# A change to a kernel

A Trainium2 kernel in raw Bass. Each change is traced through the code before it is run; then its result is given, and at the end why.

## The inputs

From the reference program:

~~~python
D_MODEL = 1024
BATCH = 1
SEQ = 256
DEPTH = 1
HEAD_DIM = 64
H_SB = 6
H_MOBA = 5
H_DSA = 5
W_SB = H_SB * HEAD_DIM
W_MOBA = H_MOBA * HEAD_DIM
W_DSA = H_DSA * HEAD_DIM
MOBA_BLOCK = 256
MOBA_TOPK = 3
MOBA_Q_CHUNK = 64
DSA_TOPK_MAX = 256
IDX_HEADS = 8
IDX_DIM = 64
Q_BLOCK = 128
D_FF = -(-8 * D_MODEL // (3 * 256)) * 256
N_BRANCH = 3
D_IN = 3 * W_SB + 3 * W_MOBA + 3 * W_DSA + IDX_HEADS * IDX_DIM + IDX_DIM + IDX_HEADS + N_BRANCH * D_MODEL
RMS_EPS = 1e-6
NEG_BIG = -1e30
ALIBI_HEADS = H_MOBA + H_DSA
kernel_name = "hybrid_sb_moba_dsa_adaln_sandwich"
_drawn_inputs = setup_inputs
def setup_inputs(seed: int = 0) -> dict:
    key = jax.random.key(seed)
    ks = jax.random.split(key, 16)
    nrm = lambda k, shape, s: jax.random.normal(k, shape, jnp.float32) * s
    L, D = DEPTH, D_MODEL
    return {
        "x": nrm(ks[0], (BATCH, SEQ, D), 1.0),
        "c": nrm(ks[1], (BATCH, D), 1.0),
        "w_ada": nrm(ks[2], (L, D, 6 * D), 0.5 * D ** -0.5),
        "b_ada": nrm(ks[3], (L, 6 * D), 0.01),
        "g_pre_mix": 1.0 + nrm(ks[4], (L, D), 0.02),
        "g_post_mix": 1.0 + nrm(ks[5], (L, D), 0.02),
        "w_in": nrm(ks[6], (L, D, D_IN), D ** -0.5),
        "b_gate": nrm(ks[7], (L, N_BRANCH * D), 0.01),
        "w_proj_sb": nrm(ks[8], (L, W_SB, D), W_SB ** -0.5),
        "w_proj_moba": nrm(ks[9], (L, W_MOBA, D), W_MOBA ** -0.5),
        "w_proj_dsa": nrm(ks[10], (L, W_DSA, D), W_DSA ** -0.5),
        "w_o": nrm(ks[11], (L, D, D), D ** -0.5),
        "g_pre_ffn": 1.0 + nrm(ks[12], (L, D), 0.02),
        "g_post_ffn": 1.0 + nrm(ks[13], (L, D), 0.02),
        "w_up": nrm(ks[14], (L, D, 2 * D_FF), D ** -0.5),
        "w_down": nrm(ks[15], (L, D_FF, D), D_FF ** -0.5),
    }
def setup_inputs(seed=0):
    import zlib
    import numpy as np
    out = dict(_drawn_inputs(seed))
    spreads = {}
    factors = {'b_ada': 2.875,
     'g_pre_mix': 2.873,
     'g_post_mix': 8.0,
     'b_gate': 21.505,
     'g_pre_ffn': 22.579,
     'g_post_ffn': 33.176}
    for name, (base, spread) in spreads.items():
        noise = np.random.default_rng([zlib.crc32(name.encode()), seed]).standard_normal(out[name].shape)
        drawn = base * np.exp(spread * noise) if base else spread * noise
        out[name] = __import__('jax').numpy.asarray(drawn.astype(out[name].dtype))
    for name, factor in factors.items():
        out[name] = (out[name] * factor).astype(out[name].dtype)
    return out
~~~

## The kernel

This version passes the check below. Parts that the changes do not touch are left out, as marked.

~~~python
from contextlib import ExitStack
import concourse.bass as bass
from concourse import mybir
F32 = mybir.dt.float32
F32R = mybir.dt.float32r
ALU = mybir.AluOpType
ACT = mybir.ActivationFunctionType
AX_X = mybir.AxisListType.X
P = 128
D = 1024
KC = D // P
S = 256
TT = S // P
HD = 64
H_SB, H_MB, H_DS, H_IX = 6, 5, 5, 8
W_SB, W_MB, W_DS, W_IX = H_SB * HD, H_MB * HD, H_DS * HD, H_IX * HD
FF = 2816
# ... lines 18 to 25 left out
BANK = 512
sizes = [W_SB] * 3 + [W_MB] * 3 + [W_DS] * 3 + [W_IX, HD, H_IX, 3 * D]
# ... lines 28 to 31 left out
GATE_BLOCKS = 3 * D // BANK
# ... lines 33 to 37 left out
PROJ_COLS = 256
N_PROJ = D // PROJ_COLS
B_PROJ = N_MIX
B_WO = B_PROJ + N_PROJ
B_FFN = B_WO + 2
FSTEP = 2 * P
N_FFN = FF // FSTEP
FIRST_BLOCK, FIRST_UNIT = 4, 10
Q_COLS, CHUNK_COLS = W_IX + HD + H_IX, W_IX + HD + H_IX + 2 * W_MB
CHUNK_BASE = [W_IX, 0, Q_COLS, Q_COLS + W_MB - HD]
def mix_units():
    units = []
    def features(b, tile, cols, base=0):
        for n, c in enumerate(range(0, cols, P)):
            units.append((b, "features", base + c, min(P, cols - c), tile + n))
    def tokens(b, what, base, cols, dest):
        for t in range(TT):
            units.append((b, what, base, cols, (t, dest)))
    def keys(b, tq, tk, cols):
        features(b, tk, cols - HD)
        units.append((b, "last head", cols - HD, P, (tk + cols // P, tq + cols // P)))
    units.append((0, "index keys and weights", 0, HD + H_IX, T_KIX))
# ... lines 60 to 62 left out
    units.append((3, "last head", W_MB - HD, P, (T_QMB + W_MB // P, T_KMB + W_MB // P)))
# ... lines 64 to 70 left out
    for g in range(3 * D // P):
        units.append((11 + g // 4, "gate", g % 4 * P, P, g))
    return units
UNITS = mix_units()
N_UNITS = len(UNITS)
FIRST_GATE = N_UNITS - 3 * D // P
UNITS_DONE = [max(n for n, u in enumerate(UNITS) if u[0] == b) + 1 for b in range(N_MIX)]
PROJ_DONE = [N_UNITS + 2 * (i + 1) for i in range(N_PROJ)]
WO_DONE = [PROJ_DONE[-1] + 4, PROJ_DONE[-1] + 6]
BLOCK_DONE = UNITS_DONE + PROJ_DONE + WO_DONE
def y_done(t, n):
    return PROJ_DONE[-1] + 3 * t + 2 + n
O_CHUNK = {"mb": [3, 3, 4, 4, 7], "sb": [0, 0, 1, 1, 2, 2], "ds": [5, 5, 6, 6, 8]}
N_OCH = 9
FULL_OCH = 7
BRANCH_CHUNKS = {"sb": [0, 1, 2], "mb": [3, 4, 7], "ds": [5, 6, 8]}
HEADS = [("mb", h, T_QMB, T_KMB, V_MB) for h in range(H_MB)]
HEADS += [("sb", h, T_QSB, T_KSB, V_SB) for h in range(H_SB)]
HEADS += [("ds", h, T_QDS, T_KDS, V_DS) for h in range(H_DS)]
# ... lines 90 to 98 left out
for _n in range(N_HEADS):
    if (_n, _n + 1) in PAIRS:
        OUTPUT_AT[HEAD_START + HEAD_EVERY * (_n + 1) + 4] = (_n, _n + 1)
    elif (_n - 1, _n) not in PAIRS:
# ... lines 103 to 131 left out
PART_COLS = [2 * D, 2 * D, D]
# ... lines 133 to 148 left out
N_RAW = B_FFN - FIRST_BLOCK
LOADS = {b: 1 for b in range(B_FFN)}
LOADS.update({b: 7 for b in range(B_PROJ, B_WO)})
LOADS.update({b: 2 for b in KEY_BLOCKS})
LOADS.update({b: 0 for b in (B_WO, B_WO + 1)})
def raw_arrivals():
    count, out = [0, 0], {}
    for b in range(FIRST_BLOCK, B_FFN):
# ... lines 157 to 159 left out
RAW_ARRIVED, RAW_COUNT = raw_arrivals()
def decoder_layer(nc, x, c, w_ada, b_ada, g_pre_mix, g_post_mix, w_in, b_gate, w_proj_sb,
                  w_proj_moba, w_proj_dsa, w_o, g_pre_ffn, g_post_ffn, w_up, w_down, out):
    ctx = ExitStack()
    with ctx:
        def sb(name, shape, dt=F32, scope=ctx):
            return scope.enter_context(nc.sbuf_tensor(name, shape, dt))
        def sem(name):
            return ctx.enter_context(nc.semaphore(name))
        raw = [sb(f"raw{i}", [P, KC * BANK]) for i in range(2)]
        whi = [sb(f"whi{i}", [P, KC * BANK], F32R) for i in range(2)]
        wlo = [sb(f"wlo{i}", [P, KC * BANK], F32R) for i in range(2)]
        xt = sb("xt", [P, TT, D])
        hcut = sb("hcut", [P, KC, 2, S], F32R)
        hhi, hlo = hcut[:, :, 0, :], hcut[:, :, 1, :]
        xn = sb("xn", [P, TT, D])
        hx = xn[:, :, :].rearrange("p t (k n) -> p t k n", n=P)
        ada_part = [xn[:, t, :] for t in range(TT)]
        diag = [xn[:, t, D - P:D] for t in range(TT)]
        gpart, gsum = [xn[:, t, :] for t in range(TT)]
# ... lines 180 to 191 left out
        ones = sb("ones", [P, P], F32R)
        qscale = sb("qscale", [P, 6])
        mix = ExitStack()
        v = sb("v", [P, TT, D], scope=mix)
# ... lines 196 to 199 left out
        acc = sb("acc", [P, 2 * D], scope=mix)
# ... lines 201 to 215 left out
        squares0 = [acc[:, D * t:D * (t + 1)] for t in range(TT)]
# ... lines 217 to 222 left out
        sb("early_pad", [P, (TT + 3 * KC // 4 + N_OCH // 4) * D + (N_OCH % 4 + FULL_OCH) * S], scope=early)
        wo_early = sb("wo_early", [P, 2, D], F32R, scope=early)
# ... lines 225 to 230 left out
        gb = [None] + [sb(f"gb{g}", [P, D], scope=ffn) for g in (1, 2)]
        draw = [sb(f"draw{i}", [P, 2, D], scope=ffn) for i in range(2)]
        dhi = [sb(f"dhi{i}", [P, 2, D], F32R, scope=ffn) for i in range(2)]
        dlo = [sb(f"dlo{i}", [P, 2, D], F32R, scope=ffn) for i in range(2)]
# ... lines 235 to 240 left out
        bank = [psum[:, i, :] for i in range(8)]
        B_UNIT, B_Z, B_T, B_O, B_ADA = 0, 2, 4, 6, 7
        B_Y = ((6, 0), (4, 6))
        B_TURNED = (2, 4)
        B_UP = ((2, 3), (0, 1))
# ... lines 246 to 255 left out
        raw_in = [sem(f"raw_in{i}") for i in range(2)]
        down_in = [sem(f"down_in{i}") for i in range(2)]
# ... lines 258 to 260 left out
        w_hi, w_lo = sem("w_hi"), sem("w_lo")
        units = sem("units")
# ... lines 263 to 273 left out
        ones_set, gate_in, gate_bias_in, gate_done, gate_hi, gate_lo, gate_ready = (
            sem("ones_set"), sem("gate_in"), sem("gate_bias_in"), sem("gate_done"), sem("gate_hi"), sem("gate_lo"), sem("gate_ready"))
# ... lines 276 to 287 left out
        up_done, down_done, silu_done, f_ready, f_hi, f_lo = (sem("up_done"), sem("down_done"), sem("silu_done"),
                                                             sem("f_ready"), sem("f_hi"), sem("f_lo"))
        d_hi, d_lo, up_hi, up_lo = sem("d_hi"), sem("d_lo"), sem("up_hi"), sem("up_lo")
        gate_summed, u_summed = sem("gate_summed"), sem("u_summed")
# ... lines 292 to 296 left out
        up_dram = w_up.rearrange("l (k p) n -> p (l k) n", p=P)
        down_dram = w_down.rearrange("l (k p) n -> p (l k) n", p=P)
# ... lines 299 to 313 left out
        def block_view(buf, b):
            if b < N_MIX:
                n = MIX_BLOCKS[b][1]
                return buf[:, 0:KC * n].rearrange("p (k n) -> p k n", n=n)
            if b < B_WO:
                return buf[:, 0:N_OCH * PROJ_COLS].rearrange("p (k n) -> p k n", n=PROJ_COLS)
            if b < B_FFN:
                return buf[:, :].rearrange("p (k n) -> p k n", n=D)
            return buf[:, :].rearrange("p (k n) -> p k n", n=BANK)
        def block_parts(b):
# ... lines 324 to 326 left out
            if b < N_MIX or b >= B_FFN:
                return [(P, slice(2 * q, 2 * q + 2), every) for q in range(4)]
            if b < B_WO:
# ... lines 330 to 332 left out
        gain_dram = nc.dram_tensor("gains", (3, D), F32).ap()
        GAIN_COLUMNS = [None, slice(0, KC), slice(KC, 2 * KC)]
        def wo_hi(half, kk):
            if half and kk < 2:
                return wo_early[:, kk, :]
            return block_view(whi[(B_WO + half) % 2], B_WO)[:, kk, :]
        def hold(b):
            return BLOCK_DONE[b - 2] if b >= 2 else 0
        @block.sync
        def _(sp):
            sp.dma_start(ccol[:, :], c.rearrange("b (p k) -> p (b k)", k=KC)).then_inc(c_in, 16)
            for t in range(TT):
                sp.dma_start(xt[:, t, :], x_dram[:, t, :]).then_inc(x_in[t], 16)
            def load_ada(half):
                for p in range(KC // 2):
                    if half:
                        sp.wait_ge(gemv, p + 1)
                    for a in range(2):
                        cols = slice(D * a + BANK * half, D * a + BANK * (half + 1))
                        sp.dma_start(ada[:, 2 * p:2 * p + 2, a, :], ada_dram[:, 2 * p:2 * p + 2, cols]).then_inc(ada_in[4 * half + p], 16)
            def load_chunk(k):
                if k >= 6:
                    sp.wait_ge(w_hi, 2 * (k - 2))
                    sp.wait_ge(w_lo, 2 * (k - 2))
                view = chunk_view(raw, None, k)
                sp.dma_start(view[:, 0:Q_COLS], in_dram[:, k, O_QIX:O_QIX + Q_COLS]).then_inc(chunk_in[k], 16)
                heads = in_dram[:, k, O_QMB:O_QMB + 2 * W_MB].rearrange("p (a n) -> p a n", a=2)
                pairs, last = view[:, Q_COLS:CHUNK_COLS - P], view[:, CHUNK_COLS - P:CHUNK_COLS]
                sp.dma_start(pairs.rearrange("p (a n) -> p a n", a=2), heads[:, :, 0:W_MB - HD]).then_inc(chunk_in[k], 16)
                sp.dma_start(last.rearrange("p (a n) -> p a n", a=2), heads[:, :, W_MB - HD:W_MB]).then_inc(chunk_in[k], 16)
            def load(b):
                dst, arrived = raw[b % 2], raw_in[b % 2]
                if b < FIRST_BLOCK + 2:
                    sp.wait_ge(w_hi, (6, 2 * KC)[b - FIRST_BLOCK])
                    sp.wait_ge(w_lo, (6, 2 * KC)[b - FIRST_BLOCK])
                else:
                    sp.wait_ge(w_hi, 4 * (b - 1))
                    sp.wait_ge(w_lo, 4 * (b - 1))
                if b < N_MIX:
                    c0, n = MIX_BLOCKS[b]
                    if b in KEY_BLOCKS:
                        view = block_view(dst, b)
                        sp.dma_start(view[:, :, 0:n - HD], in_dram[:, :, c0 + HD:c0 + n]).then_inc(arrived, 16)
                        sp.dma_start(view[:, :, n - HD:n], in_dram[:, :, c0:c0 + HD]).then_inc(arrived, 16)
                    else:
                        sp.dma_start(block_view(dst, b), in_dram[:, :, c0:c0 + n]).then_inc(arrived, 16)
                elif b < B_WO:
                    c0 = PROJ_COLS * (b - B_PROJ)
                    view = block_view(dst, b)
                    cols = slice(c0, c0 + PROJ_COLS)
                    for w, k0, n, last in ((w_proj_sb, 0, 3, None), (w_proj_moba, 3, 2, 7), (w_proj_dsa, 5, 2, 8)):
                        sp.dma_start(view[:, k0:k0 + n, :],
                                     w[0, 0:n * P, cols].rearrange("(k p) n -> p k n", p=P)).then_inc(arrived, 16)
                        if last is not None:
                            for p0 in (0, HD):
                                sp.dma_start(view[p0:p0 + HD, last, :], w[0, n * P:n * P + HD, cols]).then_inc(arrived, 16)
                else:
                    k0 = 4 * (b - B_WO)
                    for kk in range(4):
                        sp.dma_start(block_view(dst, b)[:, kk, :], wo_dram[:, k0 + kk, :]).then_inc(wo_in[k0 + kk], 16)
            for k in range(KC):
                if k % 4 == 0:
                    load_ada(k // 4)
# ... lines 396 to 426 stand in the diff
                    sp.wait_ge(x_new, 4 + 2 * t + n + 1)
                    sp.dma_start(out_dram[:, t, cols], xt[:, t, cols]).then_inc(stored, 16)
            sp.wait_ge(stored, 16 * 2 * TT)
        @block.gpsimd
        def _(pool):
            pool.memset(ident[:, :], 0.0).then_inc(consts, 1)
            pool.wait_ge(consts, 1)
            pool.affine_select(out=ident[:, :], in_=ident[:, :], compare_op=ALU.not_equal, fill=1.0,
# ... lines 435 to 447 left out
            def load_part(n):
# ... lines 449 to 453 left out
                c0 = D * (2 * g + a)
                pool.dma_start(ada_part[n % 2], ada_dram[:, k, c0:c0 + D]).then_inc(part_in[n % 2], 16)
# ... lines 456 to 458 left out
            def load_gain(g):
                pool.wait_ge(gain_out[g], 16)
                pool.dma_start(gb[g][:, :], gain_dram[g:g + 1, :].to_broadcast([P, D])).then_inc(gain_in[g], 16)
# ... lines 462 to 490 left out
            def merge_lo(f):
                pool.wait_ge(m_hi, f + 1)
                pool.tensor_tensor(hlo[:, f, :], h32[:, f, :], hhi[:, f, :].bitcast(F32), ALU.subtract).then_inc(m_lo, 1)
# ... lines 494 to 504 left out
            pool.dma_start(gb[2][:, :], g_post_ffn[0:1, :].to_broadcast([P, D])).then_inc(gain_in[2], 16)
            pool.wait_ge(up_done, 4)
            pool.wait_ge(h_lo, 4)
            pool.memset(gsum, 0.0).then_inc(gate_done, 1)
            pool.wait_ge(gate_done, 1)
            pool.dma_start(gsum[0:1, :], b_ada[0:1, 5 * D:6 * D]).then_inc(gate_bias_in, 16)
            for k in range(KC):
                pool.wait_ge(gate_done, k + 1)
                pool.dma_start(gpart, ada_dram[:, k, 5 * D:6 * D]).then_inc(gate_in, 16)
        @block.scalar
        def _(act):
# ... lines 516 to 520 left out
            def cut_hi(b, q):
                if q == 0:
                    act.wait_ge(raw_in[b % 2], RAW_ARRIVED[b])
                    if b < FIRST_BLOCK + 2:
                        act.wait_ge(chunk_done, 3 * (b - FIRST_BLOCK + 1))
                    else:
                        act.wait_ge(units, hold(b))
                p, chunks, cols = block_parts(b)[q]
                act.activation(block_view(whi[b % 2], b)[0:p, chunks, cols], block_view(raw[b % 2], b)[0:p, chunks, cols],
                               ACT.Copy).then_inc(w_hi, 1)
            def cut_wo_hi(half, kk):
                act.wait_ge(wo_in[4 * half + kk], 16)
                if not half:
                    act.wait_ge(units, hold(B_WO))
                elif kk >= 2:
                    act.wait_ge(units, hold(B_WO + 1))
                act.activation(wo_hi(half, kk), block_view(raw[(B_WO + half) % 2], B_WO)[:, kk, :], ACT.Copy).then_inc(w_hi, 1)
# ... lines 538 to 551 left out
            def cut_h(t):
                tokens = slice(P * t, P * (t + 1))
                for half, ready in enumerate((h_act, h_dve)):
                    act.wait_ge(ready, t + 1)
                    act.activation(hhi[:, 4 * half:4 * half + 4, tokens], hx[:, t, 4 * half:4 * half + 4, :],
                                   ACT.Copy).then_inc(h_hi, 1)
            def keep_gain(g):
                act.wait_ge(gain_turned, g)
                act.activation(grow[g][:, :], bank[B_ADA][0:KC, 0:P], ACT.Copy).then_inc(grow_ready, 1)
            def take_unit(u):
                b, what, c0, n, dest = UNITS[u]
                src = first_place(u) if u < FIRST_UNIT else bank[B_UNIT + u % 2]
                act.wait_ge(units, 2 * (u // 2) + 2 if u < FIRST_UNIT else u + 1)
                if what == "index keys and weights":
                    act.activation(qk[0:HD, dest, :], src[0:HD, 0:S], ACT.Copy)
                    act.activation(qk[HD:2 * HD, dest, :], src[0:HD, 0:S], ACT.Copy)
                    ins = act.activation(wixt[HD:n, :], src[HD:n, 0:S], ACT.Copy)
                elif what == "features":
# ... lines 570 to 572 left out
                    elif T_QDS <= dest < T_KDS:
                        scale = qscale[0:n, 3 + dest - T_QDS:4 + dest - T_QDS]
                    ins = act.activation(qk[0:n, dest, :], src[0:n, 0:S], ACT.Copy, scale=scale)
                elif what == "last head":
                    for part in range(2):
                        scale = {T_QMB + 2: SCALE / SLOPES[8], T_QDS + 2: SCALE / SLOPES[9]}.get(dest[part], 1.0)
                        ins = act.activation(qk[0:HD, dest[part], :], src[HD * part:HD * (part + 1), 0:S], ACT.Copy, scale=scale)
                elif what == "values":
                    ins = act.activation(v[:, dest[0], dest[1]:dest[1] + n], src[:, 0:n], ACT.Copy)
# ... lines 582 to 598 left out
            for i in (0, 2):
                act.wait_ge(x_raw_turned, i + 1)
                act.activation(h32[:, 2 * i:2 * i + 2, :], turned_two(i), ACT.Copy).then_inc(x_kept_act, 1)
            act.wait_ge(var_ready, 2)
            act.activation(root_[:, 0:TT], var[:, 0:TT], ACT.Sqrt).then_inc(sqrt_ready, 2)
            def keep_row(half):
# ... lines 605 to 607 left out
                act.activation(mrow[:, :], bank[5][:, :], ACT.Copy).then_inc(row_kept, 1)
            keep_row(0)
            for k in range(KC):
                act.wait_ge(chunk_in[k], 48)
                act.activation(chunk_view(whi, end_hi, k), chunk_view(raw, None, k), ACT.Copy).then_inc(w_hi, 2)
# ... lines 613 to 616 left out
                if k == 2:
                    act.wait_ge(consts, 3)
                    act.activation(ones[:, :], neg1[:, :], ACT.Copy, scale=-1.0).then_inc(ones_set, 1)
# ... lines 620 to 625 left out
            for u in range(FIRST_UNIT, N_UNITS):
# ... lines 627 to 647 left out
                if u in EXP_AT and EXP_AT[u] in SOFT_NO:
# ... lines 649 to 656 left out
                    for t, (c0, c1) in enumerate(((0, P), (P, CAUSAL))):
                        ins = act.activation(bufp[n % 2][:, c0:c1], bufa[n % 2][:, c0:c1], ACT.Exp,
                                             scale=SLOPES[2 * h + (branch == "ds")],
                                             bias=smax[:, n % 2, t:t + 1], accum_out=ssum[:, n % 2, t:t + 1])
                    ins.then_inc(exp_ready, 1)
                if u in OUTPUT_AT:
# ... lines 663 to 665 left out
                    act.activation(ohi[0:parts, ch, :], bank[B_O][0:parts, 0:S], ACT.Copy).then_inc(o_hi, len(heads))
                if u in SECOND_AT:
# ... lines 668 to 673 left out
                    else:
                        act.wait_ge(p_turned, SOFT_NO[n] + 1)
                        act.activation(buft[n % 2][:, :], bank[B_T][:, 0:CAUSAL], ACT.Copy).then_inc(pt_ready, 1)
# ... lines 677 to 684 left out
            def merge_hi(f):
                act.wait_ge(merged, f + 1)
                act.wait_ge(units, N_UNITS)
                act.activation(hhi[:, f, :], h32[:, f, :], ACT.Copy).then_inc(m_hi, 1)
            for f in range(KC):
                for b, q in MERGE_PIECES[f]:
                    if b < N_PROJ:
                        cut_hi(B_PROJ + b, q)
                    else:
                        cut_wo_hi(b - N_PROJ, q)
                if f:
# ... lines 696 to 710 stand in the diff
                    act.wait_ge(down_done, i - 1)
                act.activation(dhi[slot][:, :, :], draw[slot][:, :, :], ACT.Copy).then_inc(d_hi, 1)
            def norm_y(k, t):
                j = 2 + 2 * t if k == 0 else 6 + t
                for n in range(2):
                    if k == 0:
                        act.wait_ge(units, y_done(t, n))
                    else:
                        act.wait_ge(down_done, N_FFN - 2 + 2 * t + n + 1)
# ... lines 720 to 725 stand in the diff
                    act.wait_ge(x_new, 2 * t + n + 1)
                    square_sum(3 + 2 * t, n, xt[:, t, BANK * n:BANK * (n + 1)], squares[n])
                root(3 + 2 * t)
# ... lines 729 to 736 stand in the diff
            def silu_tile(i, slot, j, whole):
                if whole:
                    act.wait_ge(up_done, 2 * (j + 1))
                    src = bank[j][:, 0:S]
                else:
                    act.wait_ge(gate_summed, 2 * (i - 1) + j + 1)
                    src = fsil[slot][:, j, :]
                act.activation(fsil[slot][:, j, :], src, ACT.Silu).then_inc(silu_done, 1)
            def f_part(i, slot, j):
# ... lines 746 to 758 stand in the diff
                    cut_down_hi(0, 1, True)
                if not last:
                    cut_down_hi(i + 1, 1 - slot, first)
                f_part(i, slot, 1)
            step(0, 1, True, False)
            with act.Fori(1, N_FFN - 2, 2) as i:
                step(i, 0, False, False)
                step(i + 1, 1, False, False)
# ... lines 767 to 773 stand in the diff
                norm_y(1, t)
        @block.vector
        def _(dve):
            steps = [0]
            def then(ins):
                steps[0] += 1
                ins.then_inc(dve_step, 1)
                dve.wait_ge(dve_step, steps[0])
            def cut_lo(b, q):
                dve.wait_ge(w_hi, 4 * b + q + 1)
                p, chunks, cols = block_parts(b)[q]
                if B_PROJ <= b < B_WO and q == 3:
                    p = HD
                    if b < B_PROJ + 2:
                        dve.memset(block_view(wlo[b % 2], b)[HD:P, chunks, cols].bitcast(F32), 0.0)
                dve.tensor_tensor(block_view(wlo[b % 2], b)[0:p, chunks, cols], block_view(raw[b % 2], b)[0:p, chunks, cols],
                                  block_view(whi[b % 2], b)[0:p, chunks, cols].bitcast(F32), ALU.subtract).then_inc(w_lo, 1)
            def cut_wo_lo(half, kk):
                dve.wait_ge(w_hi, 4 * (B_WO + half) + kk + 1)
                slot = (B_WO + half) % 2
                dve.tensor_tensor(block_view(wlo[slot], B_WO)[:, kk, :], block_view(raw[slot], B_WO)[:, kk, :],
                                  wo_hi(half, kk).bitcast(F32), ALU.subtract).then_inc(w_lo, 1)
            def inverse_root(j, meanwhile=lambda: None):
                v, r, t = var[:, j:j + 1], rinv[:, j:j + 1], root_[:, j:j + 1]
                dve.wait_ge(ss_ready, 2 * j + 1)
                then(dve.tensor_scalar(v, ssq[:, j, 0:1], 1.0 / D, EPS, ALU.mult, ALU.add))
                dve.wait_ge(ss_ready, 2 * j + 2)
                dve.scalar_tensor_tensor(v, ssq[:, j, 1:2], 1.0 / D, v, ALU.mult, ALU.add).then_inc(var_ready, 1)
# ... lines 802 to 815 left out
            def cut_h(t):
                tokens = slice(P * t, P * (t + 1))
                for half in range(2):
                    dve.wait_ge(h_hi, 2 * t + half + 1)
                    dve.tensor_tensor(hlo[:, 4 * half:4 * half + 4, tokens], hx[:, t, 4 * half:4 * half + 4, :],
                                      hhi[:, 4 * half:4 * half + 4, tokens].bitcast(F32), ALU.subtract).then_inc(h_lo, 1)
            def columns(g):
                dve.wait_ge(m_turned, g)
                m, first, second = col[g][:, :], col[g][:, 0:KC], col[g][:, KC:2 * KC]
                bias = VEC_ADA + 2 * KC * g
                turned_sums = bank[B_ADA][:, :].rearrange("p (c j r) -> p j c r", c=4, j=4)[:, :, :, 0]
                then(dve.tensor_tensor(m.rearrange("p (j c) -> p j c", j=4), vecs[:, bias:bias + 2 * KC].rearrange("p (j c) -> p j c", j=4),
                                       turned_sums, ALU.subtract))
                if g == 1:
                    ins = dve.tensor_tensor(first, first, vecs[:, VEC_POST_MIX:VEC_POST_MIX + KC], ALU.mult)
                else:
                    ins = dve.scalar_tensor_tensor(first, first, 1.0, vecs[:, VEC_PRE_FFN:VEC_PRE_FFN + KC], ALU.add, ALU.mult)
                then(ins)
                dve.sem_inc(col_ready, 1)
            def accumulate(n):
                g, k, a = ADA_PARTS[n]
                sums, part = acc[:, D * a:D * (a + 1)], ada_part[n % 2]
# ... lines 838 to 840 left out
                elif n:
                    dve.wait_ge(acc_done, n)
                if k == 0:
                    ins = dve.tensor_scalar(sums, part, csil[:, 0:1], None, ALU.mult)
                else:
                    ins = dve.scalar_tensor_tensor(sums, part, csil[:, k:k + 1], sums, ALU.mult, ALU.add)
# ... lines 847 to 850 left out
            for i, (h, ds) in enumerate((h, ds) for ds in (0, 1) for h in (0, 2, 4)):
                for odd in range(2 if h < 4 else 1):
                    ins = dve.memset(qscale[HD * odd:HD * (odd + 1), i:i + 1], SCALE / SLOPES[2 * (h + odd) + ds])
# ... lines 854 to 867 left out
            then(dve.tensor_scalar(var[:, 0:TT], ssq[:, 0, :], 1.0 / D, EPS, ALU.mult, ALU.add))
# ... lines 869 to 880 left out
            def chunk_cut_lo(k):
                dve.wait_ge(w_hi, 2 * (k + 1))
                dve.tensor_tensor(chunk_view(wlo, end_lo, k), chunk_view(raw, None, k),
                                  chunk_view(whi, end_hi, k).bitcast(F32), ALU.subtract).then_inc(w_lo, 2)
# ... lines 885 to 902 left out
            def chunk_rest(k):
                dve.wait_ge(chunk_hi, k + 1)
                dve.scalar_tensor_tensor(hlo[:, k, :], htmp[k % 2], col[0][:, k:k + 1], hhi[:, k, :].bitcast(F32),
                                         ALU.add, ALU.subtract).then_inc(chunk_lo, 1)
# ... lines 907 to 918 left out
            def reach(n):
                return dsel if HEADS[n][0] == "ds" else dist
            for u in range(FIRST_UNIT, N_UNITS):
# ... lines 922 to 940 left out
                if u in OUTPUT_AT:
# ... lines 942 to 945 left out
                    dve.tensor_tensor(lo, bank[B_O][0:parts, 0:S], ohi[0:parts, ch, :].bitcast(F32),
                                      ALU.subtract).then_inc(o_lo, len(heads))
# ... lines 948 to 966 left out
                if u in SCORES_AT and SCORES_AT[u] in SOFT_NO:
# ... lines 968 to 971 left out
                    slope = SLOPES[2 * h + (branch == "ds")]
# ... lines 973 to 1003 left out
            def merge_tile(f):
# ... lines 1005 to 1007 left out
                dve.wait_ge(units, N_UNITS + f + 1)
# ... lines 1009 to 1011 left out
                    dve.tensor_tensor(gp[f % 2][br], bank[2 * br + 1 - f % 2][:, 0:S], gates[:, KC * br + f, :], ALU.mult).then_inc(gated, 1)
            for f in range(KC):
                if f:
                    merge_tile(f)
                for b, q in MERGE_PIECES[f]:
                    if b < N_PROJ:
                        cut_lo(B_PROJ + b, q)
                    else:
# ... lines 1020 to 1025 stand in the diff
                def gain(n):
                    dve.wait_ge(ss_ready, 2 * j + n + 1)
                    ins = dve.tensor_tensor(xn[:, t, halves[n]], bank[B_Y[k][t] + n][:, :], gb[k + 1][:, halves[n]], ALU.mult)
                    ins.then_inc(dve_scaled, 1)
                if t == 0 and k == 0:
                    dve.wait_ge(gain_in[1], 16)
# ... lines 1032 to 1046 stand in the diff
            for t in range(TT):
# ... lines 1048 to 1053 stand in the diff
            def halves_sum(dst, src):
                return dve.tensor_reduce(dst, src.rearrange("p (a s) -> p s a", a=2), AX_X, ALU.add)
            def gate_sum(i, slot, j):
                if j == 0:
                    dve.wait_ge(f_hi, 2 * (i - 1))
                dve.wait_ge(up_done, 4 * i + 2 * j + 1)
                halves_sum(fsil[slot][:, j, :], bank[B_UP[j][0]]).then_inc(gate_summed, 1)
            def f_tile(i, slot, j, whole=False):
# ... lines 1062 to 1065 left out
                dve.wait_ge(up_done, 4 * i + 2 * j + 2)
                halves_sum(usum[:, j, :], bank[B_UP[j][1]]).then_inc(u_summed, 1)
                dve.wait_ge(silu_done, 2 * i + j + 1)
                dve.wait_ge(u_summed, 2 * (i - 1) + j + 1)
                dve.tensor_tensor(fsil[slot][:, j, :], usum[:, j, :], fsil[slot][:, j, :], ALU.mult).then_inc(f_ready, 1)
            def f_rest(i, slot, j):
                dve.wait_ge(f_hi, 2 * i + j + 1)
                dve.tensor_tensor(flo[slot][:, j, :], fsil[slot][:, j, :], fhi[slot][:, j, :].bitcast(F32), ALU.subtract).then_inc(f_lo, 1)
            def gate_part_sum(i):
                dve.wait_ge(gate_bias_in, 16)
                dve.wait_ge(gate_done, i)
# ... lines 1077 to 1091 stand in the diff
                f_tile(i, slot, 1, first)
                if first:
                    cut_down_lo(0, 1)
                if not last:
                    cut_down_lo(i + 1, 1 - slot)
                f_rest(i, slot, 1)
            step(0, 1, False, True)
            with dve.Fori(1, N_FFN - 2, 2) as i:
                step(i, 0, False)
                gate_part_sum(i)
                step(i + 1, 1, False)
# ... lines 1103 to 1109 stand in the diff
            for n in range(2):
                cols = slice(BANK * n, BANK * (n + 1))
                then(dve.tensor_tensor(gb[2][:, cols], gb[2][:, cols], bank[B_UP[0][n]][:, :], ALU.mult))
            for t in range(TT):
                add_residual(1, t)
        @block.tensor
        def _(pe):
            def three(dst, a, b, first, last):
                pe.matmul(dst, a[0], b[0], start=first, stop=False)
                pe.matmul(dst, a[0], b[1], start=False, stop=False)
                return pe.matmul(dst, a[1], b[0], start=False, stop=last)
            def row_products(half, p):
# ... lines 1122 to 1124 left out
                elif p == 0:
# ... lines 1126 to 1152 left out
            def first_unit(u, k):
                b, what, c0, n, dest = UNITS[u]
                base = CHUNK_COLS - P if what == "last head" else CHUNK_BASE[b] + c0
                wh, wl = [chunk_view(x, ends, k)[:, base:base + n] for x, ends in ((whi, end_hi), (wlo, end_lo))]
                dst = first_place(u)[0:n, :]
                pe.matmul(dst, wh, hhi[:, k, :], start=k == 0 and u in (1, 2, 4, 6, 8), stop=False, skip_group_check=True)
                pe.matmul(dst, wh, hlo[:, k, :], start=False, stop=False, skip_group_check=True)
                return pe.matmul(dst, wl, hhi[:, k, :], start=False, stop=k == KC - 1, skip_group_check=True)
# ... lines 1161 to 1185 left out
            def unit(u):
# ... lines 1187 to 1191 left out
                w = [block_view(x[b % 2], b)[:, :, c0:c0 + n] for x in (whi, wlo)]
                for k in range(KC):
                    if k % 2 == 0 and UNITS[u - 1][0] != b:
                        pe.wait_ge(w_hi, 4 * b + k // 2 + 1)
                        pe.wait_ge(w_lo, 4 * b + k // 2 + 1)
# ... lines 1197 to 1203 left out
                mm.then_inc(units, 1)
# ... lines 1205 to 1215 left out
            def scores(together):
                for n in together:
# ... lines 1218 to 1220 left out
                    elif m in SB_NO:
# ... lines 1222 to 1231 left out
            def second(n):
# ... lines 1233 to 1238 left out
                else:
# ... lines 1240 to 1243 left out
                    for m in range(n + 2):
                        if m < N_HEADS and z_place(m) == B_T and HEADS[m][0] == "ds":
# ... lines 1246 to 1249 left out
            def output(heads):
# ... lines 1251 to 1257 left out
                for keys in range(2):
                    for n in heads:
                        h, v0 = HEADS[n][1], HEADS[n][4]
                        p0, a = HD * (h % 2), buft[n % 2]
                        dst, cols = bank[B_O][p0:p0 + HD, :], slice(v0 + HD * h, v0 + HD * (h + 1))
                        if keys == 0:
                            pe.matmul(dst[:, 0:S], v[:, 0, cols], a[:, 0:S], start=True, stop=False, skip_group_check=True)
                        else:
                            pe.matmul(dst[:, P:S], v[:, 1, cols], a[:, S:CAUSAL], start=False, stop=True,
# ... lines 1267 to 1282 left out
            for k in range(KC):
                pe.wait_ge(w_hi, 2 * (k + 1))
                pe.wait_ge(w_lo, 2 * (k + 1))
                pe.wait_ge(chunk_hi, k + 1)
                pe.wait_ge(chunk_lo, k + 1)
                for n in range(FIRST_UNIT):
# ... lines 1289 to 1298 left out
                    if k == KC - 1:
                        mm.then_inc(units, 1)
                    elif n == FIRST_UNIT - 1:
# ... lines 1302 to 1336 left out
            for f in range(KC):
                b = B_PROJ + f // 2
                if f % 2 == 0:
                    pe.wait_ge(w_hi, 4 * (b + 1))
                    pe.wait_ge(w_lo, 4 * (b + 1))
# ... lines 1342 to 1346 left out
                elif f == 1:
# ... lines 1348 to 1350 left out
                w = [block_view(x[b % 2], b)[:, :, P * (f % 2):P * (f % 2 + 1)] for x in (whi, wlo)]
                for i, branch in enumerate(("sb", "mb", "ds")):
# ... lines 1353 to 1359 left out
                mm.then_inc(units, 1)
            def out_part(t, half, n, kk):
                b, k, cols = B_WO + half, 4 * half + kk, slice(BANK * n, BANK * (n + 1))
                return three(bank[B_Y[0][t] + n][:, :], [x[:, k, P * t:P * (t + 1)] for x in (hhi, hlo)],
                             [wo_hi(half, kk)[:, cols], block_view(wlo[b % 2], b)[:, kk, cols]],
                             k == 0, k == KC - 1)
            for t in range(TT):
                if t == 1:
                    pe.wait_ge(gated, 3 * KC)
                for kk in range(4):
                    if t == 0:
                        pe.wait_ge(w_hi, 4 * B_WO + kk + 1)
                        pe.wait_ge(w_lo, 4 * B_WO + kk + 1)
# ... lines 1373 to 1375 left out
                mm.then_inc(units, 1)
                for n in range(2):
                    for kk in range(4):
                        if t == 0 and n == 0:
                            pe.wait_ge(w_hi, 4 * (B_WO + 1) + kk + 1)
                            pe.wait_ge(w_lo, 4 * (B_WO + 1) + kk + 1)
                            pe.wait_ge(m_lo, 4 + kk + 1)
                        mm = out_part(t, 1, n, kk)
                    mm.then_inc(units, 1)
                    if t == 1 and n == 0:
                        turn_x(0)
            def first_up(t, j):
                w = block_view(raw[1], B_FFN)
                for a in range(2):
                    for k in range(KC):
# ... lines 1391 to 1394 left out
                        mm = pe.matmul(bank[j][:, S * a + P * t:S * a + P * (t + 1)],
                                       w[:, k, FSTEP * a + P * j:FSTEP * a + P * (j + 1)], hx[:, t, k, :],
                                       start=k == 0, stop=k == KC - 1)
                return mm
            pe.wait_ge(raw_in[1], RAW_COUNT[1] + 32)
# ... lines 1400 to 1403 left out
            for j in range(2):
                first_up(1, j).then_inc(up_done, 2)
            def up(i, slot, first):
                if not first:
                    pe.wait_ge(up_hi, 4 * i)
                    pe.wait_ge(up_lo, 4 * i)
                for j in range(2):
                    if first and j == 0:
                        pe.wait_ge(h_lo, 4)
                    if first and j == 1:
                        pe.wait_ge(f_ready, 2)
                    for a in range(2):
                        if not first:
                            if a == 0:
                                pe.wait_ge(gate_summed, 2 * (i - 2) + j + 1)
                            else:
                                pe.wait_ge(u_summed, 2 * (i - 2) + j + 1)
                        dst = bank[B_UP[j][a]]
                        for k in range(KC):
# ... lines 1423 to 1429 stand in the diff
            def down_part(i, slot, t, n, first, last):
                for j in range(2):
                    mm = three(bank[B_Y[1][t] + n][:, :], [x[:, j, P * t:P * (t + 1)] for x in (fhi[slot], flo[slot])],
                               [x[slot][:, j, BANK * n:BANK * (n + 1)] for x in (dhi, dlo)],
                               first and j == 0, last and j == 1)
                return mm
            def down_ready(i):
                pe.wait_ge(d_hi, i + 1)
                pe.wait_ge(d_lo, i + 1)
                pe.wait_ge(f_lo, 2 * (i + 1))
            def down(i, slot, first):
                down_ready(i)
                for t in range(TT):
                    for n in range(2):
                        mm = down_part(i, slot, t, n, first, False)
                mm.then_inc(down_done, 1)
            def gate_rows():
                pe.wait_ge(ones_set, 1)
                pe.wait_ge(gate_hi, 1)
                pe.wait_ge(gate_lo, 1)
                pe.wait_ge(gate_summed, 2 * (N_FFN - 2) + 1)
# ... lines 1451 to 1458 stand in the diff
            with pe.Fori(2, N_FFN - 1, 2) as i:
                up(i, 1, False)
                down(i - 1, 0, False)
                up(i + 1, 0, False)
                down(i, 1, False)
            up(N_FFN - 1, 1, False)
            down_ready(N_FFN - 2)
            for t in range(TT):
# ... lines 1467 to 1475 left out
_OUTS = [((1, S, D), "float32")]
# ... lines 1477 to 1493 left out
~~~

## The check

Each version is built for the chip and then run in the instruction-level simulator with its race detector on. The run must end, and the outputs must be finite and agree with the reference within bounds. A version can fail by a data race, a semaphore race, a deadlock, NaN or inf, wrong values, a read of memory that it has not written, or a refusal by the build. The simulator fills memory that was never written with NaN and refuses most reads of bytes that still belong to an earlier tile.

## Change 1, to the kernel above

~~~diff
--- before.py
+++ after.py
@@ -396,31 +396,37 @@
                 load_chunk(k)
             for b in range(FIRST_BLOCK, B_FFN):
                 load(b)
-            def load_step(i, slot, first, third=False):
-                view = block_view(raw[slot], B_FFN).rearrange("p k (a n) -> p k a n", a=2)
-                if first:
-                    sp.wait_ge(w_hi, 4 * (B_WO + 1 + i))
-                    sp.wait_ge(w_lo, 4 * (B_WO + 1 + i))
-                elif third:
-                    sp.wait_ge(up_done, 4)
-                else:
-                    sp.wait_ge(up_hi, 4 * (i - 2))
-                    sp.wait_ge(up_lo, 4 * (i - 2))
+            def load_up(i, part):
+                view = block_view(raw[part], B_FFN).rearrange("p k (a n) -> p k a n", a=2)
                 for a in range(2):
-                    sp.dma_start(view[:, :, a, :], up_dram[:, :, bass.ds(i * FSTEP + FF * a, FSTEP)]).then_inc(raw_in[slot], 16)
-                if first:
+                    sp.dma_start(view[:, :, a, :], up_dram[:, :, bass.ds(i * FSTEP + FF * a, FSTEP)]).then_inc(raw_in[part], 16)
+            def load_down(i, slot):
+                sp.dma_start(draw[slot][:, :, :], down_dram[:, bass.ds(2 * i, 2), :]).then_inc(down_in[slot], 16)
+            for i in range(2):
+                sp.wait_ge(w_hi, 4 * (B_WO + 1 + i))
+                sp.wait_ge(w_lo, 4 * (B_WO + 1 + i))
+                load_up(i, 1 - i)
+                if i == 0:
                     sp.wait_ge(units, BLOCK_DONE[B_WO - 1])
                     sp.wait_ge(merged, KC)
-                else:
-                    sp.wait_ge(d_hi, i - 1)
-                    sp.wait_ge(d_lo, i - 1)
-                sp.dma_start(draw[slot][:, :, :], down_dram[:, bass.ds(2 * i, 2), :]).then_inc(down_in[slot], 16)
-            load_step(0, 1, True)
-            load_step(1, 0, True)
-            load_step(2, 1, False, True)
+                load_down(i, 1 - i)
+            def load_step(i, part):
+                sp.wait_ge(up_hi, 4 * (i - 2))
+                sp.wait_ge(up_lo, 4 * (i - 2))
+                load_up(i, part)
+                sp.wait_ge(d_hi, i - 1)
+                sp.wait_ge(d_lo, i - 1)
+                load_down(i, 1 - part)
+            sp.wait_ge(up_hi, 4)
+            sp.wait_ge(up_lo, 4)
+            load_up(2, 0)
+            sp.wait_ge(d_hi, 1)
+            sp.wait_ge(d_lo, 1)
+            load_down(2, 1)
+            sp.wait_ge(up_done, 4)
             with sp.Fori(3, N_FFN - 1, 2) as i:
-                load_step(i, 0, False)
-                load_step(i + 1, 1, False)
+                load_step(i, 1)
+                load_step(i + 1, 0)
             for t in range(TT):
                 for n in range(2):
                     cols = slice(BANK * n, BANK * (n + 1))
@@ -696,15 +702,18 @@
                     merge_hi(f - 1)
             merge_hi(KC - 1)
             load_roots()
-            def cut_up_hi(i, slot, q, first=False):
+            def second_up_hi(q):
                 if q == 0:
-                    act.wait_ge(raw_in[slot], RAW_COUNT[slot] + 16 * (i + 1 + slot))
-                    if first:
-                        act.wait_ge(units, BLOCK_DONE[B_WO + 1])
-                    else:
-                        act.wait_ge(up_done, 4 * (i - 1))
-                act.activation(block_view(whi[slot], B_FFN)[:, 2 * q:2 * q + 2, :],
-                               block_view(raw[slot], B_FFN)[:, 2 * q:2 * q + 2, :], ACT.Copy).then_inc(up_hi, 1)
+                    act.wait_ge(raw_in[0], RAW_COUNT[0] + 32)
+                    act.wait_ge(units, BLOCK_DONE[B_WO])
+                act.activation(block_view(whi[1], B_FFN)[:, 2 * q:2 * q + 2, :],
+                               block_view(raw[0], B_FFN)[:, 2 * q:2 * q + 2, :], ACT.Copy).then_inc(up_hi, 1)
+            def cut_up_hi(i, part, q):
+                if q == 0:
+                    act.wait_ge(raw_in[part], RAW_COUNT[part] + 16 * (i + 2 - part))
+                    act.wait_ge(up_done, 4 * (i - 1))
+                act.activation(block_view(whi[part], B_FFN)[:, 2 * q:2 * q + 2, :],
+                               block_view(raw[part], B_FFN)[:, 2 * q:2 * q + 2, :], ACT.Copy).then_inc(up_hi, 1)
             def cut_down_hi(i, slot, first=False):
                 act.wait_ge(down_in[slot], 8 * (i + 1 + slot))
                 if not first:
@@ -720,6 +729,7 @@
                     square_sum(j, n, bank[B_Y[k][t] + n][:, :], squares[n])
                     if k == 0 and t == 1 and n == 0:
                         modulate(0)
+                        second_up_hi(1)
                 root(j)
             def norm_new_x(t):
                 for n in range(2):
@@ -729,8 +739,11 @@
             squares = [f[:, :, :].rearrange("p j n -> p (j n)") for f in fsil]
             norm_y(0, 0)
             norm_new_x(0)
+            second_up_hi(0)
             norm_y(0, 1)
             norm_new_x(1)
+            second_up_hi(2)
+            second_up_hi(3)
             modulate(1)
             for t in range(TT):
                 cut_h(t)
@@ -746,13 +759,13 @@
                 act.wait_ge(f_ready, 2 * i + j + 1)
                 act.activation(fhi[slot][:, j, :], fsil[slot][:, j, :], ACT.Copy).then_inc(f_hi, 1)
             def step(i, slot, first, last):
-                if not last:
-                    for q in range(4 if first else 2):
-                        cut_up_hi(i + 1, 1 - slot, q, first)
+                if not last and not first:
+                    for q in range(2):
+                        cut_up_hi(i + 1, slot, q)
                 silu_tile(i, slot, 0, first)
                 if not last and not first:
                     for q in range(2, 4):
-                        cut_up_hi(i + 1, 1 - slot, q, first)
+                        cut_up_hi(i + 1, slot, q)
                 f_part(i, slot, 0)
                 silu_tile(i, slot, 1, first)
                 if first:
@@ -767,7 +780,7 @@
             step(N_FFN - 2, 0, False, False)
             act.wait_ge(up_done, 4 * (N_FFN - 1))
             act.wait_ge(gate_done, KC + 1)
-            act.activation(whi[0][:, 0:D], gsum, ACT.Copy).then_inc(gate_hi, 1)
+            act.activation(whi[1][:, 0:D], gsum, ACT.Copy).then_inc(gate_hi, 1)
             step(N_FFN - 1, 1, False, True)
             load_roots()
             for t in range(TT):
@@ -1020,6 +1033,10 @@
                         cut_wo_lo(b - N_PROJ, q)
                 if f == 0:
                     merge_tile(0)
+            def second_up_lo(q):
+                dve.wait_ge(up_hi, q + 1)
+                dve.tensor_tensor(block_view(wlo[1], B_FFN)[:, 2 * q:2 * q + 2, :], block_view(raw[0], B_FFN)[:, 2 * q:2 * q + 2, :],
+                                  block_view(whi[1], B_FFN)[:, 2 * q:2 * q + 2, :].bitcast(F32), ALU.subtract).then_inc(up_lo, 1)
             def add_residual(k, t):
                 j = 2 + 2 * t if k == 0 else 6 + t
                 halves = [slice(BANK * n, BANK * (n + 1)) for n in range(2)]
@@ -1032,15 +1049,16 @@
                 gain(0)
                 if k == 0 and t == 1:
                     modulate(0)
+                    second_up_lo(1)
                 inverse_root(j, lambda: gain(1))
                 for n in range(2):
                     dve.wait_ge(dve_scaled, 2 * (2 * k + t) + n + 1)
                     dve.scalar_tensor_tensor(xt[:, t, halves[n]], xn[:, t, halves[n]], rinv[:, j:j + 1], xt[:, t, halves[n]],
                                              ALU.mult, ALU.add).then_inc(x_new, 1)
-            def cut_up_lo(i, slot, q):
+            def cut_up_lo(i, part, q):
                 dve.wait_ge(up_hi, 4 * (i - 1) + q + 1)
-                dve.tensor_tensor(block_view(wlo[slot], B_FFN)[:, 2 * q:2 * q + 2, :], block_view(raw[slot], B_FFN)[:, 2 * q:2 * q + 2, :],
-                                  block_view(whi[slot], B_FFN)[:, 2 * q:2 * q + 2, :].bitcast(F32), ALU.subtract).then_inc(up_lo, 1)
+                dve.tensor_tensor(block_view(wlo[part], B_FFN)[:, 2 * q:2 * q + 2, :], block_view(raw[part], B_FFN)[:, 2 * q:2 * q + 2, :],
+                                  block_view(whi[part], B_FFN)[:, 2 * q:2 * q + 2, :].bitcast(F32), ALU.subtract).then_inc(up_lo, 1)
             def cut_down_lo(i, slot):
                 dve.wait_ge(d_hi, i + 1)
                 dve.tensor_tensor(dlo[slot][:, :, :], draw[slot][:, :, :], dhi[slot][:, :, :].bitcast(F32), ALU.subtract).then_inc(d_lo, 1)
@@ -1048,6 +1066,8 @@
                 add_residual(0, t)
                 inverse_root(3 + 2 * t)
                 spread_root(3 + 2 * t, t)
+                for q in ((0,), (2, 3))[t]:
+                    second_up_lo(q)
             modulate(TT - 1)
             for t in range(TT):
                 cut_h(t)
@@ -1077,15 +1097,15 @@
                 dve.wait_ge(gate_in, 16 * i)
                 dve.scalar_tensor_tensor(gsum, gpart, csil_all[:, bass.ds(i - 1, 1)], gsum, ALU.mult, ALU.add).then_inc(gate_done, 1)
             def step(i, slot, last, first=False):
-                if not last:
-                    for q in range(4 if first else 2):
-                        cut_up_lo(i + 1, 1 - slot, q)
+                if not last and not first:
+                    for q in range(2):
+                        cut_up_lo(i + 1, slot, q)
                 if not first:
                     gate_sum(i, slot, 0)
                 f_tile(i, slot, 0, first)
                 if not last and not first:
                     for q in range(2, 4):
-                        cut_up_lo(i + 1, 1 - slot, q)
+                        cut_up_lo(i + 1, slot, q)
                 f_rest(i, slot, 0)
                 if not first:
                     gate_sum(i, slot, 1)
@@ -1103,7 +1123,7 @@
                 gate_part_sum(i + 1)
             step(N_FFN - 2, 0, False)
             dve.wait_ge(gate_hi, 1)
-            dve.tensor_tensor(wlo[0][:, 0:D], gsum, whi[0][:, 0:D].bitcast(F32), ALU.subtract).then_inc(gate_lo, 1)
+            dve.tensor_tensor(wlo[1][:, 0:D], gsum, whi[1][:, 0:D].bitcast(F32), ALU.subtract).then_inc(gate_lo, 1)
             step(N_FFN - 1, 1, True)
             dve.wait_ge(gain_in[2], 16)
             dve.wait_ge(gate_ready, 1)
@@ -1423,7 +1443,7 @@
                             if first and j == 0 and a == 0 and k % 2 == 0:
                                 pe.wait_ge(up_hi, k // 2 + 1)
                                 pe.wait_ge(up_lo, k // 2 + 1)
-                            wh, wl = [block_view(x[slot], B_FFN)[:, k, FSTEP * a + P * j:FSTEP * a + P * (j + 1)] for x in (whi, wlo)]
+                            wh, wl = [block_view(x[1 - slot], B_FFN)[:, k, FSTEP * a + P * j:FSTEP * a + P * (j + 1)] for x in (whi, wlo)]
                             pe.matmul(dst[:, :], wh, hcut[:, k, :, :].rearrange("p a s -> p (a s)"), start=k == 0, stop=False)
                             mm = pe.matmul(dst[:, S:2 * S], wl, hhi[:, k, :], start=False, stop=k == KC - 1)
                         mm.then_inc(up_done, 1)
@@ -1451,8 +1471,8 @@
                 pe.wait_ge(u_summed, 2 * (N_FFN - 2) + 1)
                 for n in range(2):
                     cols = slice(BANK * n, BANK * (n + 1))
-                    pe.matmul(bank[B_UP[0][n]][:, :], ones[:, :], whi[0][:, cols], start=True, stop=False)
-                    mm = pe.matmul(bank[B_UP[0][n]][:, :], ones[:, :], wlo[0][:, cols], start=False, stop=True)
+                    pe.matmul(bank[B_UP[0][n]][:, :], ones[:, :], whi[1][:, cols], start=True, stop=False)
+                    mm = pe.matmul(bank[B_UP[0][n]][:, :], ones[:, :], wlo[1][:, cols], start=False, stop=True)
                 mm.then_inc(gate_ready, 1)
             up(1, 0, True)
             down(0, 1, True)
~~~

### Trace

1. Hunks, in order.
- SP: `load_up(i, part)` and `load_down(i, slot)` split apart. Up blocks 0 and 1 still go to raw[1] and raw[0]. Up 2 now goes to raw[0], up 3 to raw[1], and so on. Semaphores: w_hi, w_lo, units, merged, up_hi, up_lo, d_hi, d_lo, up_done, raw_in, down_in.
- ACT: new `second_up_hi(q)` cuts raw[0] into whi[1]; `cut_up_hi(i, part, q)` has a new raw_in count. Calls are placed inside and around `norm_y` and `norm_new_x`. `step` cuts up blocks into `slot`, not `1 - slot`, and cuts no up block in the first step. The gate row goes to whi[1].
- DVE: `second_up_lo(q)` writes wlo[1]; its calls, `step` and the gate row's low part change the same way.
- PE: `up` reads `x[1 - slot]`; `gate_rows` reads whi[1] and wlo[1].

2. Constants. The gate units start at block 11 and 24 of them fill 6 blocks, so N_MIX = 17, B_PROJ = 17, B_WO = 21, B_FFN = 23 and N_FFN = 11. W_o half 0 therefore uses slot 1 and half 1 uses slot 0. `wo_hi(1, kk)` takes `wo_early` for kk < 2 and whi[0] otherwise, so half 1 never reads whi[1].

3. Is whi[1] free when `second_up_hi(0)` writes it? It waits `units, BLOCK_DONE[B_WO]`, which is PROJ_DONE[-1] + 4. In the PE loop each t gives one increment after half 0 and two after half 1: t=0 gives +1 to +3, and t=1 half 0 gives +4. That is the last reader of whi[1] and wlo[1] for W_o. The DVE read of whi[1] in `cut_wo_lo(0, kk)` is covered too, because PE waited `w_lo, 4 * B_WO + kk + 1` before those matmuls. Later q calls follow q = 0 on the ACT queue, behind that same wait.

4. Is wlo[1] free for `second_up_lo`? It waits `up_hi, q + 1`, raised by an ACT instruction that follows the units wait. The order carries over, and its reads of whi[1] and raw[0] are ordered by the same wait. ACT calls q in the order 0, 1 (inside `norm_y(0, 1)`), 2, 3. DVE calls 0 after t=0, 1 inside `add_residual(0, 1)`, then 2 and 3. The counts match the pieces.

5. Is raw[0] filled? SP at i=1 waits w_hi and w_lo at 4*(21+1+1) = 92, which is all W_o cuts, then issues two DMAs of 16. `second_up_hi(0)` waits RAW_COUNT[0] + 32. The next raw[0] load, up 2, comes after `up_hi, 4` and `up_lo, 4`, so both readers have finished and no later increment can satisfy the earlier wait.

6. Can the new calls close a cycle? DVE's `second_up_lo(0)` needs ACT's `second_up_hi(0)`, which needs units +4. PE reaches +4 before `turn_x(0)`, which stands after +5. ACT's `norm_new_x(0)` precedes it and needs x_new and DVE's `inverse_root(3)`; both stand before `second_up_lo(0)` on DVE. For q = 1, ACT runs square_sum n=0, `modulate(0)`, then the cut; DVE runs `gain(0)`, `modulate(0)`, then the low cut, and only afterwards needs the n=1 square sum. For q = 2 and 3, ACT first needs x_new from t=1, which DVE produces before it waits for up_hi 3. The modulate and spread bodies are left out, but their relative order on the two engines is unaltered. No cycle is visible.

7. SP's order after the first loads: up_hi and up_lo at 4, load_up(2,0), d_hi and d_lo at 1, load_down(2,1), up_done at 4, then the loop. d_hi 1 comes from `cut_down_hi(0, 1, True)` in ACT step 0, which needs only `first_up` results and down 0, already issued. No later load is needed for that.

8. Loads in the loop: i = 3, 5, 7, 9.
- `load_step(3, 1)` overwrites raw[1], read directly by `first_up`. `up_done` 4 is the completion of the last `first_up`, and matmuls complete in program order by the Trainium skill's TensorE page, so its readers are done.
- `load_step(4, 0)` waits up_hi and up_lo at 8, which is up 2's cut; `load_step(5, 1)` waits 12, up 3's cut. The last, `load_step(10, 0)`, waits 32, which covers up 8.
- Down: i=3 waits d at 2 before draw[0] (down 1); i=4 waits 3 before draw[1] (down 2). Slots remain 1 for even and 0 for odd, so `8 * (i + 1 + slot)` still gives 16, 32, 48.

9. Does `RAW_COUNT[part] + 16 * (i + 2 - part)` fit the new placement? raw[0] gets ups 1, 2, 4, 6, 8, 10, with totals 32, 64, 96 to 192. The formula gives 64 at i=2, 96 at 4 and 192 at 10. raw[1] gets ups 0, 3, 5, 7, 9, totals 32 to 160; the formula gives 64 at i=3 and 160 at 9. They agree. Each refill waits for up_hi from a cut that follows the preceding raw_in wait, so no early completion can mix in.

10. Reuse of whi and wlo in the loop. ACT `step(1, 0)` cuts up 2 into whi[0], waiting `up_done` 4*(2-1) = 4. whi[0] last held W_o half 1, whose matmuls precede `first_up` on PE, so 4 covers them; PE's w_lo waits cover DVE's earlier reads. `step(2, 1)` cuts up 3 into whi[1] at up_done 8, when up 1 has finished. In general 4*(i-1) is the end of up i-2, the previous holder. DVE follows through `4 * (i - 1) + q + 1`: up 2 waits 5 to 8.

11. PE side. `up(1, 0, True)` reads x[1], `up(2, 1)` x[0], `up(3, 0)` x[1], `up(10, 1)` x[0]. These match the cuts. Up 1 waits `up_hi, k // 2 + 1` and up_lo, and each piece is k = 2q and 2q+1. Up i waits 4*i, the right total.

12. Waits lost with the first step's cut: raw_in[0] and `BLOCK_DONE[B_WO + 1]` (+6). ACT still waits `y_done(1, 1)` = +6 in `norm_y(0, 1)` before `cut_h` overwrites hhi, so W_o's reads of hhi remain closed. Does an earlier up_hi let up 1 overwrite a live bank? Its banks 2 and 3 at j=0 stay behind `h_lo, 4`, which follows modulation and both `cut_h` calls. Banks 0 and 1 at j=1 stay behind `f_ready, 2`, which follows both first silu tiles and the u reads.

13. Gate row. ACT waits up_done 40, the end of up 9, which is the last reader of whi[1] and wlo[1]. Up 10 sits in slot 0, untouched. PE waited up_lo 36 for up 9, so DVE's read of whi[1] has finished too. DVE's wlo[1] write waits gate_hi, and PE waits gate_hi and gate_lo. `step(10, ..., True)` cuts no up block, so nothing overwrites the row. Had the row stayed in whi[0], it would have met up 10; every one of its uses was moved.

14. Operands: the new instructions are SBUF copies and subtractions of the same shapes, dtypes and partition starts as the existing cuts. No allocation is added. The new names are defined before they are called.

15. Weighing. No fault is found. The riskiest new access is the early write of whi[1] while W_o is still running, closed by `act.wait_ge(units, BLOCK_DONE[B_WO])`; next is the gate row in slot 1, closed by `act.wait_ge(up_done, 4 * (N_FFN - 1))`. The remaining doubt lies in left-out bodies. The forecast is that the version will pass.

Verdict before the run: it passes the check (chance of passing: 91 in 100).

### Result

The version passed the check. It also gave the right result on a Trainium2 chip.

## Why change 1 passed

A near version failed with a data race:

~~~text
RaceCondition: Single-core race (core 0)
WRITE(whi0) without proper synchronization with prior op READ(whi0) which is PE instruction #2631, but this WRITE is only synchronized with PE instructions through #2630.
Prior Instruction I-4615 :  PE Matmult wait:S[gate_summed]>=17 out=[dt.float32@psum_set+1024:[[4096, 128], [1, 512]]] in=[dt.float32r@hcut_set:[[4096, 128], [1, 512]], dt.float32r@whi0_set:[[4096, 128], [1, 128]]] start_tensor_calc=True stop_tensor_calc=False tile_size=(128, 128) tile_position=(0, 0) 
[cut]
~~~

From that version to this one:

~~~diff
--- before.py
+++ after.py
@@ -781,5 +781,5 @@
             act.wait_ge(up_done, 4 * (N_FFN - 1))
             act.wait_ge(gate_done, KC + 1)
-            act.activation(whi[0][:, 0:D], gsum, ACT.Copy).then_inc(gate_hi, 1)
+            act.activation(whi[1][:, 0:D], gsum, ACT.Copy).then_inc(gate_hi, 1)
             step(N_FFN - 1, 1, False, True)
             load_roots()
@@ -1124,5 +1124,5 @@
             step(N_FFN - 2, 0, False)
             dve.wait_ge(gate_hi, 1)
-            dve.tensor_tensor(wlo[0][:, 0:D], gsum, whi[0][:, 0:D].bitcast(F32), ALU.subtract).then_inc(gate_lo, 1)
+            dve.tensor_tensor(wlo[1][:, 0:D], gsum, whi[1][:, 0:D].bitcast(F32), ALU.subtract).then_inc(gate_lo, 1)
             step(N_FFN - 1, 1, True)
             dve.wait_ge(gain_in[2], 16)
@@ -1472,6 +1472,6 @@
                 for n in range(2):
                     cols = slice(BANK * n, BANK * (n + 1))
-                    pe.matmul(bank[B_UP[0][n]][:, :], ones[:, :], whi[0][:, cols], start=True, stop=False)
-                    mm = pe.matmul(bank[B_UP[0][n]][:, :], ones[:, :], wlo[0][:, cols], start=False, stop=True)
+                    pe.matmul(bank[B_UP[0][n]][:, :], ones[:, :], whi[1][:, cols], start=True, stop=False)
+                    mm = pe.matmul(bank[B_UP[0][n]][:, :], ones[:, :], wlo[1][:, cols], start=False, stop=True)
                 mm.then_inc(gate_ready, 1)
             up(1, 0, True)
~~~

The risk lies in the gate row, because the change swaps which slot each up block is cut into. Blocks now go by `part`: PE reads `x[1 - slot]`, so `up(N_FFN - 1, 1, False)` reads whi[0] and wlo[0], and `up` 9 reads whi[1]. ACT writes the row after `act.wait_ge(up_done, 4 * (N_FFN - 1))`, which is 40: ups 0 to 9 have finished and up 10 need not have. A slot is therefore free only if up 10 does not use it. That is whi[1] now; in the kernel before, up 10 read slot 1, so whi[0] was free.

The near version kept the row in whi[0]. Its message pairs WRITE(whi0) with a matmul that reads whi0 after `gate_summed>=17`. By `2 * (i - 2) + j + 1`, 17 means i = 10, j = 0: the first matmul of up 10. The ACT write was ordered only through the PE instruction before it. The low part in wlo[0] had the same exposure, which the message does not name.

The deciding rule, from the message, is that a write needs ordering against each earlier read of the same bytes. In this version ACT, DVE and `gate_rows` all use slot 1.

The trace in hindsight. The forecast was right. Step 13 decided it and foresaw the near version's fault: "Had the row stayed in whi[0], it would have met up 10".

Step 9 is false in "Each refill waits for up_hi from a cut that follows the preceding raw_in wait". Up 3 into raw[1] waits up_hi 4, which is up 1's cut from raw[0]; up 0 in raw[1] has no cut. There `sp.wait_ge(up_done, 4)` closes it, after PE's raw_in[1] wait.

Step 12 is false in "Waits lost": raw_in[0]. The same count, RAW_COUNT[0] + 32, is awaited in `second_up_hi`.

Steps 6 and 12 rested partly on left-out bodies of modulate and f_tile; the pass shows no deadlock or race there in the simulator.

To carry over. When a change swaps which double-buffer slot each block uses, recheck every borrower of a slot: its wait must cover the last block now held there, and every engine that touches the borrowed bytes must move with it.
